# A change to a kernel

A Trainium2 kernel in Tile for eight cores. Each change is traced through the code before it is run; then its result is given, and at the end why.

## The inputs

From the reference program:

~~~python
D_MODEL = 1024
BATCH = 1
SEQ = 1024
DEPTH = 2
GRID_W = 64
CTX_LEN = 256
N_MIXERS = 4
ATT_HEADS = 8
ATT_DK = 64
ATT_DV = 2 * ATT_DK
ATT_QK_WIDTH = ATT_HEADS * 2 * ATT_DK
ATT_WIDTH = ATT_HEADS * ATT_DV
Q_BLOCK = 128
ROPE_BASE = 10000.0
CONF_WIDTH = D_MODEL
CONF_KW = 31
SC_WIDTH = D_MODEL
SC_KW = 3
POOL_WIDTH = D_MODEL
POOL_WINDOWS = (2, 4, 8, 16)
POOL_GROUP = POOL_WIDTH // len(POOL_WINDOWS)
DEEPNORM_ALPHA = (2 * DEPTH) ** 0.25
DEEPNORM_BETA = (8 * DEPTH) ** -0.25
LN_EPS = 1e-5
kernel_name = "hybrid_interleaved_diffusion_block"
_drawn_inputs = setup_float32
def setup_float32(seed: int = 0) -> dict:
    key = jax.random.key(0)
    ks = iter(jax.random.split(key, 64))
    nrm = lambda shape, s: jax.random.normal(next(ks), shape, jnp.float32) * s
    nA, nB, nC, nD = (_layers_of_kind(k) for k in range(N_MIXERS))
    D = D_MODEL
    return {
        "x": nrm((BATCH, SEQ, D), 1.0),
        "c": nrm((BATCH, D), 1.0),
        "ctx": nrm((BATCH, CTX_LEN, D), 1.0),
        "c_ctx": nrm((D,), 1.0),
        "mod_w": nrm((DEPTH, D, 3 * D), D ** -0.5),
        "mod_b": nrm((DEPTH, 3 * D), 0.02),
        "ln_g": 1.0 + nrm((DEPTH, D), 0.05),
        "ln_b": nrm((DEPTH, D), 0.02),
        "attn_w_in": nrm((nA, D, 2 * ATT_QK_WIDTH + 2 * ATT_WIDTH), D ** -0.5),
        "attn_w_out": nrm((nA, ATT_WIDTH, D), ATT_WIDTH ** -0.5 * DEEPNORM_BETA),
        "attn_lambda_q1": nrm((nA, ATT_DK), 0.1),
        "attn_lambda_k1": nrm((nA, ATT_DK), 0.1),
        "attn_lambda_q2": nrm((nA, ATT_DK), 0.1),
        "attn_lambda_k2": nrm((nA, ATT_DK), 0.1),
        "attn_subln_g": 1.0 + nrm((nA, ATT_DV), 0.05),
        "conf_w_in": nrm((nB, D, 3 * CONF_WIDTH), D ** -0.5),
        "conf_dw_w": nrm((nB, CONF_KW, CONF_WIDTH), CONF_KW ** -0.5),
        "conf_dw_b": nrm((nB, CONF_WIDTH), 0.02),
        "conf_ln_g": 1.0 + nrm((nB, CONF_WIDTH), 0.05),
        "conf_ln_b": nrm((nB, CONF_WIDTH), 0.02),
        "conf_w_out": nrm((nB, CONF_WIDTH, D), CONF_WIDTH ** -0.5 * DEEPNORM_BETA),
        "sc_w_in": nrm((nC, D, 4 * SC_WIDTH), D ** -0.5),
        "sc_conv_w": nrm((nC, SC_KW, SC_WIDTH), SC_KW ** -0.5),
        "sc_w_out": nrm((nC, SC_WIDTH, D), SC_WIDTH ** -0.5 * DEEPNORM_BETA),
        "pool_w_in": nrm((nD, D, 2 * POOL_WIDTH), D ** -0.5),
        "pool_w_group": nrm((nD, len(POOL_WINDOWS), POOL_GROUP, POOL_GROUP), POOL_GROUP ** -0.5),
        "pool_scale": 1.0 + nrm((nD, POOL_WIDTH), 0.1),
        "pool_w_out": nrm((nD, POOL_WIDTH, D), POOL_WIDTH ** -0.5 * DEEPNORM_BETA),
    }
def setup_float32(seed=0):
    import zlib
    import numpy as np
    out = dict(_drawn_inputs(seed))
    spreads = {}
    factors = {'mod_b': 5.643,
     'attn_lambda_q1': 200.0,
     'attn_lambda_q2': 45.952,
     'attn_lambda_k2': 23.464,
     'attn_subln_g': 8.0,
     'conf_dw_b': 8.0,
     'conf_ln_g': 8.0,
     'conf_ln_b': 29.984}
    for name, (base, spread) in spreads.items():
        noise = np.random.default_rng([zlib.crc32(name.encode()), seed]).standard_normal(out[name].shape)
        drawn = base * np.exp(spread * noise) if base else spread * noise
        out[name] = __import__('jax').numpy.asarray(drawn.astype(out[name].dtype))
    for name, factor in factors.items():
        out[name] = (out[name] * factor).astype(out[name].dtype)
    return out
def setup_inputs():
    return {k: jnp.asarray(v).astype(jnp.bfloat16) for k, v in setup_float32(0).items()}
~~~

## The kernel

This version passes the check below. Parts that the changes do not touch are left out, as marked.

~~~python
import math
import numpy as np
import ml_dtypes
import concourse.bass as bass
from concourse import mybir
from concourse.masks import make_identity
from concourse.libnrt import logical_to_physical_core_id, get_dma_mask_from_physical
BF = mybir.dt.bfloat16
F32 = mybir.dt.float32
AF = mybir.ActivationFunctionType
OP = mybir.AluOpType
AX = mybir.AxisListType
# ... lines 13 to 15 left out
EPS = 1e-5
# ... lines 17 to 52 left out
def kernel(tc, ins, outs):
    nc = tc.nc
    out = outs[0]
    pid = nc.partition_id()
# ... lines 57 to 60 left out
    with tc.sbuf_pool(name="sb", bufs=1) as sb, tc.sbuf_pool(name="wk", bufs=2) as wk, \
            tc.psum_pool(name="ps", bufs=1) as pp, \
            tc.manual_schedule(engines={mybir.EngineType.PE, mybir.EngineType.DVE, mybir.EngineType.Activation}):
        def S(shape, dt, name, tag=None):
            return sb.tile(shape, dt, name=name, tag=tag or name)
        def big():
            return pp.tile([128, 1024], F32, name="big", tag="big", bufs=2)
        def av(name):
            return pp.tile([128, 512], F32, name=name, tag="av", bufs=3)
        pre = [True]
        def misc(shape, dt):
            if pre[0]:
                return pp.tile(shape, dt, name="avm", tag="av", bufs=3)
            return pp.tile(shape, dt, name="misc", tag="misc", bufs=1)
        ld = nc.sync.dma_start
# ... lines 76 to 83 left out
        ld(out=xo[:], in_=ins["x"][0])
        nc.scalar.dma_start(out=ccol[:, 0:1], in_=ins["c"].rearrange("o p -> p o"))
        ld(out=ccol[:, 1:2], in_=ins["c_ctx"].rearrange("(p o) -> p o", o=1))
        nc.scalar.dma_start(out=mw0[:], in_=ins["mod_w"][0, :, 0:2048])
        ld(out=co[:], in_=ins["ctx"][0])
        ld(out=mbr[:], in_=ins["mod_b"].rearrange("l (i p) -> (l i) p", p=128))
        wact = S([1, 1], F32, "wact")
        nc.scalar.activation(wact[:], warm[0:1, 0:1], AF.Tanh)
        ident_t = S([128, 128], BF, "ident")
        make_identity(nc, ident_t[:])
        ident = ident_t[:]
# ... lines 95 to 99 left out
        def fill(n):
            fp_ = pp.tile([128, 512], F32, name="fill", tag="misc", bufs=1)
            for _ in range(n):
                nc.tensor.matmul(fp_[:], lhsT=warm[:, 0:128], rhs=warm[:], start=True, stop=True)
        fill(5)
        def fill_big(n):
            fp_ = big()
# ... lines 107 to 113 stand in the diff
        e4 = cb[:, 128:160]
        msk = cb[0:32, 160:164]
        sel = cb[0:32, 164:172]
        mm = nc.tensor.matmul
        negh = S([128, 1], F32, "negh")
        nc.gpsimd.memset(negh[:], -0.5)
        inv = S([128, 1], BF, "inv")
        nc.gpsimd.memset(inv[:], 1.0 / 1024)
        def tr(o, i, idn):
            mm(o, lhsT=i, rhs=idn, start=True, stop=True, is_transpose=True)
        xT = S([128, 8, 128], BF, "xT")
        cxT = S([128, 8, 32], BF, "cxT")
        def xtr(j):
            tps = pp.tile([128, 2, 128], BF, name="tps", tag="av", bufs=3)
            for i in range(2):
                k = 2 * j + i
                tr(tps[:, i, :], xo[:, 128 * k:128 * k + 128], ident)
            nc.vector.tensor_copy(xT[:, 2 * j:2 * j + 2, :], tps[:])
# ... lines 132 to 137 left out
        nc.vector.scalar_tensor_tensor(csl[:], cth[:], 1.0, chf[:], op0=OP.add, op1=OP.mult)
# ... lines 139 to 141 left out
        def modpart(n, mw, mps, w):
            for i in range(n):
                last = mm(mps[:, i * w:i * w + w], lhsT=mw[:, 128 * i:128 * i + 128], rhs=csl[:, 0:w], start=(i == 0), stop=True,
# ... lines 145 to 149 left out
        fill(1)
# ... lines 151 to 154 left out
        cps_ = pp.tile([128, 8, 32], BF, name="ctps", tag="av", bufs=3)
        for k in range(8):
            tr(cps_[:, k, :], co[:, 128 * k:128 * k + 128], ident[0:32, 0:32])
        nc.vector.tensor_copy(cxT[:], cps_[:])
        mbp = misc([128, 48], BF)
        tr(mbp[:], mbr[:], ident[0:48, 0:48])
# ... lines 161 to 164 left out
        fill(7)
        mcp0 = S([128, 8, 32], F32, "mcp0")
        with tc.collective(replica_groups=G, shared_outs=[xal[:], cal[:], mcp0[:]], sems=6) as cc:
            def agx(j):
                return cc.remote_dma_broadcast_einops(xall[j], xT[:, 2 * j:2 * j + 2, :], remote_sem=cc.sems[j],
# ... lines 170 to 172 left out
            n1, n2, n3 = agx(1), agx(2), agx(3)
            n4 = cc.remote_dma_broadcast_einops(cal[:], cxT[:], remote_sem=cc.sems[5], repeat="R p k f -> S p R k f")
            cc.wait_inc(cc.sems[0], n0, acquire=[xall[0]])
            fence0 = cc.wait_inc(cc.sems[4], nr, acquire=[mcp0[:]])
            cc.wait_inc(cc.sems[1], n1, acquire=[xall[1]])
            cc.wait_inc(cc.sems[2], n2, acquire=[xall[2]])
            cc.wait_inc(cc.sems[3], n3, acquire=[xall[3]])
# ... lines 180 to 187 stand in the diff
        ldl(colev, out=cb[:], in_=d_cb[:])
        ldl(colev, out=cos[:], in_=d_cos[:])
        ldl(colev, out=sin[:], in_=d_sin[:])
# ... lines 191 to 199 stand in the diff
        wci = ins["conf_w_in"][0].rearrange("(k p) n -> p k n", p=128)
        wc = [S([128, 3072], BF, f"wc{k}") for k in range(8)]
        vrow = S([33, 128], BF, "vrow")
        wcr = S([32, 128], BF, "wcr")
        ldl(fence0, out=vrow[0:8, :], in_=ins["conf_ln_g"].rearrange("o (k p) -> (o k) p", p=128))
        ldl(fence0, out=vrow[8:16, :], in_=ins["conf_ln_b"].rearrange("o (k p) -> (o k) p", p=128))
        ldl(fence0, out=vrow[16:24, :], in_=ins["ln_g"][0:1].rearrange("o (k p) -> (o k) p", p=128))
        ldl(fence0, out=vrow[24:32, :], in_=ins["ln_b"][0:1].rearrange("o (k p) -> (o k) p", p=128))
# ... lines 208 to 213 stand in the diff
            nc.vector.tensor_reduce(dst, src, axis=AX.X, op=OP.add)
            nc.vector.tensor_add(dst, dst, bias)
        def misc1(shape, dt):
            return pp.tile(shape, dt, name="misc", tag="misc", bufs=1)
        def gate_diag(l, g):
            gc = S([128, 8], F32, f"gatec{l}")
            nc.vector.tensor_scalar_mul(gc[:], g, 1.0 / ALPHA)
            gd = S([128, 8, 128], BF, f"gated{l}", "gated")
            for k in range(8):
                nc.vector.tensor_scalar_mul(gd[:, k, :], ident, gc[:, k:k + 1])
            W["gd", l] = gd
            W["gr", l] = S([128, 1024], BF, f"gater{l}", "gater")
        def gate_mm(l, h):
            ps = misc1([128, 512], F32)
            mm(ps[:], lhsT=onesb, rhs=W["gd", l][:, 4 * h:4 * h + 4, :].rearrange("p a b -> p (a b)"), start=True, stop=True)
            W["gps", l, h] = ps
        def gate_ev(l, h):
            nc.vector.tensor_copy(W["gr", l][:, 512 * h:512 * h + 512], W["gps", l, h][:])
        mc0 = S([128, 16, 2], F32, "mc0")
        modsum(mc0[:], mcp0[:].rearrange("p r (i w) -> p i w r", w=2), mbc[:, 0:16].unsqueeze(2).to_broadcast([128, 16, 2]))
        hx = [S([128, 1024], BF, f"hx{k}") for k in range(8)]
        hc = [S([128, 256], BF, f"hc{k}") for k in range(8)]
        qT = S([128, 1024], BF, "qT")
        kT = S([128, 1280], BF, "kT")
        qk0 = [big(), big()]
        qk1 = [av("qps1"), av("kps1")]
        def mod_x(k):
            xa = xall[k // 2]
            nc.vector.tensor_scalar(hx[k][:].rearrange("p (r f) -> p r f", r=8), xa[:, :, k % 2, 0:128],
                                    mc0[:, 8 + k, 0:1], mc0[:, k, 0:1], op0=OP.mult, op1=OP.add)
        def mod_c(k):
            nc.vector.tensor_scalar(hc[k][:].rearrange("p (r f) -> p r f", r=8), cal[:, :, k, :],
                                    mc0[:, 8 + k, 1:2], mc0[:, k, 1:2], op0=OP.mult, op1=OP.add)
        def proj(dst, w, h, kk):
            for k in kk:
                mm(dst[:, 0:512], lhsT=wa[w][:, k, :], rhs=hx[k][:, 512 * h:512 * h + 512], start=(k == 0), stop=(k == 7))
        qb = {}
        def evac(which, c, n=512):
            if (which, c // 512) not in qb:
                qb[which, c // 512] = tuple(wk.tile([128, 512], BF, name=nm, bufs=4) for nm in ("qb", "t1", "t2"))
            o = c % 512
            nc.scalar.copy(qb[which, c // 512][0][:, o:o + n], (qk0, qk1)[c // 512][which][:, o:o + n])
        def rope_cos(which, c, n=512, e=None):
            t, t1, _ = qb[which, c // 512]
            o = c % 512
            (e or nc.vector).tensor_tensor(out=t1[:, o:o + n], in0=t[:, o:o + n], in1=cos[:, c:c + n], op=OP.mult)
        def rope_mm(which, c, ps, n=512):
            o = c % 512
            mm(ps, lhsT=rm, rhs=qb[which, c // 512][0][:, o:o + n], start=True, stop=True)
            qb["ps", which, c] = ps
        def rope_sin(which, c, n=512):
            o = c % 512
            nc.vector.tensor_mul(qb[which, c // 512][2][:, o:o + n], qb["ps", which, c], sin[:, c:c + n])
# ... lines 267 to 290 left out
        rope_add(1, 0, 256)
        proj(qk1[1], 1, 1, (2,))
        rope_mm(1, 256, av("rk0")[:, 0:256], 256)
        rope_cos(1, 256, 256)
        rope_sin(1, 256, 256)
        rope_add(1, 256, 256)
        proj(qk1[1], 1, 1, (3,))
# ... lines 298 to 329 stand in the diff
        def rsqrt_(dst, var, eps):
            n = dst.shape[1]
            ve = wk.tile([128, 4], F32, name="ve")
            nc.vector.tensor_scalar_add(ve[:, 0:n], var, eps)
            nc.gpsimd.tensor_tensor(out=dst, in0=ve[:, 0:n], in1=negh[:].to_broadcast([128, n]), op=OP.pow)
        def fold_sg():
            sgc = S([128, 1], F32, "sgc")
            nc.vector.tensor_scalar_mul(sgc[:], sg[:], 0.8)
            nc.vector.tensor_scalar_mul(W["gr", 0][:], W["gr", 0][:], sgc[:])
        def prep_lambda():
            lpf = S([64, 2], F32, "lpf")
            nc.vector.tensor_mul(lpf[:, 0:1], lq[:, 0:1], lq[:, 1:2])
            nc.vector.tensor_mul(lpf[:, 1:2], lq[:, 2:3], lq[:, 3:4])
            W["lpf"] = lpf
        def lambda_exp(lps):
            le = S([128, 2], F32, "le")
            nc.scalar.activation(le[:], lps, AF.Exp)
            nlam = S([128, 1], F32, "nlam")
# ... lines 348 to 354 stand in the diff
            W["vcol"] = vcol
        def prep_mod1():
            mc1 = S([128, 24], F32, "mc1")
            modsum(mc1[:], mcp1[:].rearrange("p r i -> p i r"), mbc[:, 24:48])
            vcol = W["vcol"]
            acol = S([128, 8], F32, "acol")
            bcol = S([128, 8], F32, "bcol")
# ... lines 362 to 364 left out
            W["acol"], W["bcol"] = acol, bcol
            gate_diag(1, mc1[:, 16:24])
        def prep_conv():
            wrep = S([32, 4, 4, 32], BF, "wrep")
            nc.vector.tensor_tensor(out=wrep[:], in0=wcr[:].rearrange("p (g c) -> p g c", g=4).unsqueeze(2).to_broadcast([32, 4, 4, 32]),
                                    in1=msk.unsqueeze(1).unsqueeze(3).to_broadcast([32, 4, 4, 32]), op=OP.mult)
            W["wrep"] = wrep
        def prep_conv2():
            wrep = W["wrep"]
            wps = big()[:, 0:32]
            for g in range(4):
                mm(wps[:, 8 * g:8 * g + 8], lhsT=wrep[:, g].rearrange("p s c -> p (s c)"), rhs=sel, start=True, stop=True)
# ... lines 377 to 379 left out
            nc.gpsimd.tensor_tensor(out=w4[:], in0=wcol[:].unsqueeze(2).to_broadcast([128, 32, 32]),
                                    in1=e4.unsqueeze(1).to_broadcast([128, 32, 32]), op=OP.mult)
            W["w4"] = w4
        def gfold(l, key, ks, e=nc.vector):
            def f():
                w = wo if l == 0 else W["wco"]
                for k in ks:
                    e.tensor_tensor(out=w[:, k, :], in0=w[:, k, :], in1=W["gr", l][:], op=OP.mult)
            return f
        def kctx():
            kcps = av("kc")[:, 0:256]
            for k in range(8):
                mm(kcps, lhsT=wa[1][:, k, :], rhs=hc[k][:], start=(k == 0), stop=(k == 7))
            nc.vector.tensor_copy(kT[:, 1024:1280], kcps)
        wo = S([128, 8, 1024], BF, "wo")
        def gate0_part():
            gmp = misc1([128, 10], F32)
            modpart(8, mwg, gmp, 1)
            mm(gmp[:, 8:10], lhsT=onesf[0:64, :], rhs=W["lpf"][:], start=False, stop=True, skip_group_check=True)
            colg = S([128, 10], F32, "mcolg")
            nc.vector.tensor_copy(colg[:], gmp[:])
            W["colg"] = colg
            gcp = S([128, 8, 8], F32, "gcp")
            W["gcp"] = gcp
            with tc.collective(replica_groups=G, shared_outs=[gcp[:]], sems=1) as cc:
                n = cc.remote_dma_broadcast_einops(gcp[:], colg[:, 0:8], remote_sem=cc.sems[0], repeat="R p f -> S p R f")
                fence2 = cc.wait_inc(cc.sems[0], n, acquire=[gcp[:]])
# ... lines 407 to 414 stand in the diff
            gate_diag(0, g0[:])
# ... lines 416 to 425 stand in the diff
        accs = {}
        def score(s):
            qh, kt = s // 10, s % 10
            sp = big()
            ks = slice(128 * kt, 128 * kt + 128)
            for m in range(2):
                hp = slice(64 * m, 64 * m + 64)
                mm(sp[:, 512 * m:512 * m + 512], lhsT=kT[hp, ks], rhs=qT[hp, 512 * qh:512 * qh + 512], start=True, stop=True)
            p = wk.tile([128, 1024], BF, name="pexp", bufs=4)[:] if s % 12 < 4 else px[:, s % 12 - 4, :]
            nc.scalar.activation(p, sp[:], AF.Exp, scale=0.125)
            pts[s] = p
# ... lines 437 to 440 left out
        def attend(s):
            qh, kt = s // 10, s % 10
            if kt == 0:
                accs[qh] = [av(f"acc{b}") for b in range(3)]
            p = pts[s]
            for i in range(8):
                c0 = 512 * (i % 2) + 128 * (i // 2)
                mm(slot(accs[qh], i), lhsT=p[:, c0:c0 + 128], rhs=vts[kt][:], start=(kt == 0 and i in (0, 1, 6)),
                   stop=(kt == 9), skip_group_check=True)
        def NB(b):
            return 3 if b < 2 else 2
        def view(acc, b):
            return acc[b][:, 0:129 * NB(b)].rearrange("p (a c) -> p a c", c=129)
        lm = S([128, 8], F32, "lm")
# ... lines 455 to 461 stand in the diff
        def lam_mix(i, a, b):
            t0 = wk.tile([128, 128], F32, name="t0", bufs=4)
            lc = 8 * (i // 4) + i % 4
            nc.scalar.activation(t0[:], a, AF.Copy, scale=lrs[:, lc:lc + 1])
            nc.vector.scalar_tensor_tensor(oo_[:, i, :], b, lm[:, i:i + 1], t0[:], op0=OP.mult, op1=OP.add)
        def combine0():
            lr = lrs[:, 0:8]
# ... lines 469 to 471 left out
            nc.vector.tensor_scalar_mul(lm[:, 0:4], lr[:, 4:8], W["nlam"][:])
            for i in range(4):
                lam_mix(i, slot(accs[0], 2 * i)[:, 0:128], slot(accs[0], 2 * i + 1)[:, 0:128])
        def sumsq(i, act=False):
            o = oo_[:, i, :]
            jk = wk.tile([128, 128], F32, name="jk")
            if act:
# ... lines 479 to 497 stand in the diff
                    c0 = 512 * m + 128 * i
                    mm(t[:, 129 * m:129 * m + 129], lhsT=pts[10 + kt][:, c0:c0 + 128], rhs=vts[kt][:],
                       start=(kt == 0 and m == 0), stop=(kt == 9), skip_group_check=True)
        def pair_row(i):
            t = accs[1, i]
            lr2 = lrs[:, 8:16].rearrange("p (m q) -> p m q", m=2)
            nc.vector.reciprocal(lr2[:, :, i], t[:, 0:258].rearrange("p (a c) -> p a c", c=129)[:, :, 128])
            nc.vector.tensor_scalar_mul(lm[:, 4 + i:5 + i], lrs[:, 12 + i:13 + i], W["nlam"][:])
        def pair_mix(i):
            t = accs[1, i]
            lam_mix(4 + i, t[:, 0:128], t[:, 129:257])
            sumsq(4 + i)
            rsqrt_(rs[:, 4 + i:5 + i], ss[:, 4 + i:5 + i], EPS)
        def safe_attention():
            qz = S([128, 2, 128], BF, "qz", "jk0")
            nc.vector.memset(qz[:], 0.0)
            with tc.For_i(0, 8) as qt:
                for m in range(2):
                    hp = slice(64 * m, 64 * m + 64)
                    nc.vector.tensor_copy(qz[hp, m, :], qT[hp, bass.ds(qt * 128, 128)])
                ls = wk.tile([128, 4], F32, name="ls")
                mx = wk.tile([128, 4], F32, name="mxs")
                acc = av("sacc")
                for m in range(2):
                    sa, sc = big(), big()
                    q = qz[:, m, :]
                    mm(sa[:, 0:512], lhsT=q, rhs=kT[:, 0:512], start=True, stop=True)
                    mm(sa[:, 512:1024], lhsT=q, rhs=kT[:, 512:1024], start=True, stop=True)
                    mm(sc[:, 0:256], lhsT=q, rhs=kT[:, 1024:1280], start=True, stop=True)
                    nc.vector.tensor_reduce(mx[:, 0:1], sa[:], axis=AX.X, op=OP.max)
                    nc.vector.tensor_reduce(mx[:, 1:2], sc[:, 0:256], axis=AX.X, op=OP.max)
                    nc.vector.tensor_tensor(out=mx[:, 2:3], in0=mx[:, 0:1], in1=mx[:, 1:2], op=OP.max)
                    nc.vector.tensor_scalar_mul(mx[:, 3:4], mx[:, 2:3], -0.125)
                    pa = wk.tile([128, 1024], BF, name="pa", tag="pexp", bufs=4)
                    pb = wk.tile([128, 1024], BF, name="pb", tag="pexp", bufs=4)
                    nc.scalar.activation(pa[:], sa[:], AF.Exp, scale=0.125, bias=mx[:, 3:4])
                    nc.scalar.activation(pb[:, 0:256], sc[:, 0:256], AF.Exp, scale=0.125, bias=mx[:, 3:4])
                    for k2 in range(5):
                        tpp = misc([128, 2, 128], BF)
                        for i in range(2):
                            kt = 2 * k2 + i
                            tr(tpp[:, i, :], pa[:, 128 * kt:128 * kt + 128] if kt < 8 else pb[:, 128 * (kt - 8):128 * (kt - 8) + 128], ident)
                        pT = wk.tile([128, 2, 128], BF, name="pT", tag="t1", bufs=4)
                        nc.vector.tensor_copy(pT[:], tpp[:])
                        for i in range(2):
                            mm(acc[:, 256 * m:256 * m + 129], lhsT=pT[:, i, :], rhs=vts[2 * k2 + i][:],
                               start=(k2 == 0 and i == 0), stop=(k2 == 4 and i == 1))
                    nc.vector.reciprocal(ls[:, m:m + 1], acc[:, 256 * m + 128:256 * m + 129])
                nc.vector.tensor_mul(ls[:, 2:3], ls[:, 1:2], W["nlam"][:])
                t0 = wk.tile([128, 128], F32, name="st0", tag="t0", bufs=4)
                nc.vector.tensor_scalar_mul(t0[:], acc[:, 0:128], ls[:, 0:1])
                oo = wk.tile([128, 128], F32, name="so", tag="t0", bufs=4)
                nc.vector.scalar_tensor_tensor(oo[:], acc[:, 256:384], ls[:, 2:3], t0[:], op0=OP.mult, op1=OP.add)
                jk = wk.tile([128, 128], F32, name="sjk", tag="jk")
# ... lines 552 to 564 stand in the diff
        proj(qk1[1], 1, 1, range(4, 8))
        for k in range(1, 8):
# ... lines 567 to 612 stand in the diff
        gate_ev(0, 0)
        score(16)
        score(17)
        attend(6)
        gate_mm(0, 1)
        attend(7)
        gate_ev(0, 1)
# ... lines 620 to 698 stand in the diff
            n1 = cc.remote_dma_broadcast_einops(mcp1[:], col1[:], remote_sem=cc.sems[1], repeat="R p f -> S p R f")
            fence3 = cc.wait_inc(cc.sems[0], n, acquire=[yA[:]])
# ... lines 701 to 710 stand in the diff
        g1r = S([128, 1024], BF, "ln_g1", "cos")
        b1r = S([128, 1024], BF, "ln_b1", "sin")
        ldl(fence3, out=g1r[:], in_=ins["ln_g"][1].partition_broadcast(128))
        ldl(fence3, out=b1r[:], in_=ins["ln_b"][1].partition_broadcast(128))
        GR = ((0, 512), (512, 384), (896, 128))
        xps = [av(f"xp{g}") for g in range(3)]
        for ps, (c0, n) in zip(xps, GR):
            mm(ps[:, 0:n], lhsT=ident, rhs=xo[:, c0:c0 + n], start=True, stop=False)
        prep_conv2()
# ... lines 720 to 726 stand in the diff
        nc.vector.memset(u4[:, :, 0:16], 0.0)
        nc.vector.memset(u4[:, :, 1036:1056], 0.0)
# ... lines 729 to 735 stand in the diff
        for h in range(2):
            mm(W["gps1"][h], lhsT=onesb, rhs=W["gd", 1][:, 4 * h:4 * h + 4, :].rearrange("p a b -> p (a b)"),
               start=True, stop=True)
        fill(4)
        mv0 = S([128, 2], F32, "mv0")
        nc.vector.bn_aggr(mv0[:], st0[:])
        nmu0 = S([128, 1], F32, "nmu0")
        rst0 = S([128, 1], F32, "rst0")
        rsqrt_(rst0[:], mv0[:, 1:2], EPS / (ALPHA * ALPHA))
# ... lines 745 to 747 left out
        nc.vector.tensor_scalar(xc[1][:, 0:384], xps[1][:, 0:384], mv0[:, 0:1], None, op0=OP.subtract)
        nc.scalar.activation(xc[1][:, 384:512], xps[2][:, 0:128], AF.Identity, bias=nmu0[:])
        dg0 = S([128, 128], BF, "dg0")
        nc.vector.tensor_scalar_mul(dg0[:], ident, rst0[:])
        h1 = [S([128, 128], BF, f"h1_{k}") for k in range(8)]
        tbm = misc1([128, 512], F32)
        tb = {0: tps2[0][:, 0:128], 1: tps2[0][:, 128:256], 2: tbm[:, 0:128], 3: tbm[:, 128:256],
              6: tbm[:, 256:384], 7: tbm[:, 384:512], 4: xps[2][:, 0:128], 5: xps[2][:, 128:256]}
        for k in tb:
            mm(tb[k], lhsT=xc[k // 4][:, 128 * (k % 4):128 * (k % 4) + 128],
               rhs=dg0[:], start=(k in (0, 2, 4)), stop=True, skip_group_check=True)
        for k in range(8):
            if (k // 2) % 2:
                nc.scalar.activation(h1[k][:], tb[k], AF.Identity, scale=acol[:, k:k + 1], bias=bcol[:, k:k + 1])
            else:
                nc.vector.tensor_scalar(h1[k][:], tb[k], acol[:, k:k + 1], bcol[:, k:k + 1], op0=OP.mult, op1=OP.add)
        for h in range(2):
            nc.vector.tensor_copy(W["gr", 1][:, 512 * h:512 * h + 512], W["gps1"][h])
# ... lines 766 to 768 left out
        nc.gpsimd.tensor_tensor(out=x1[:], in0=x1[:], in1=g0r[:], op=OP.mult)
        nc.gpsimd.tensor_tensor(out=x1[:], in0=x1[:], in1=b0r[:], op=OP.add)
        uT = S([128, 8, 128], BF, "uT", "hx2")
        for j in range(2):
            gg = av("gg")
            gas = (av("ga0"), av("ga1"))
            for dst, base, ii in ((gg, 1024, (0, 1, 2, 3)), (gas[0], 0, (0, 1)), (gas[1], 0, (2, 3))):
                for k in range(8):
                    for i in ii:
                        c0 = base + 128 * (4 * j + i)
                        mm(dst[:, 128 * (i - ii[0]):128 * (i - ii[0]) + 128], lhsT=wc[k][:, c0:c0 + 128], rhs=h1[k][:],
# ... lines 780 to 782 left out
            for e in range(2):
                nc.vector.scalar_tensor_tensor(uT[:, 4 * j + 2 * e:4 * j + 2 * e + 2, :].rearrange("p a b -> p (a b)"),
                                               th[:, 256 * e:256 * e + 256], 1.0, gas[e][:, 0:256], op0=OP.add, op1=OP.mult)
# ... lines 786 to 792 left out
        gfold(1, 1, range(8))()
        zs = S([128, 8, 128], BF, "zs", "hx3")
        for j in range(2):
            gg = av("zz")
            for i in range(4):
                c0 = 2048 + 128 * (4 * j + i)
                for k in range(8):
                    mm(gg[:, 128 * i:128 * i + 128], lhsT=wc[k][:, c0:c0 + 128], rhs=h1[k][:], start=(k == 0), stop=(k == 7))
            nc.scalar.activation(zs[:, 4 * j:4 * j + 4, :].rearrange("p a b -> p (a b)"), gg[:], AF.Silu)
        cv = S([128, 8, 128], BF, "cv", "hx4")
        sq = S([128, 8, 128], BF, "sq", "hx6")
        stp = misc1([128, 8, 2], F32)
        def stats(hs):
            for k in range(hs.start, hs.stop):
                for a, src in enumerate((cv, sq)):
                    mm(stp[:, k, a:a + 1], lhsT=src[:, k, :], rhs=inv[:], start=(k == 0 and a == 0), stop=True,
                       skip_group_check=True)
        prev = None
        for t0_, n in ((0, 512), (512, 384), (896, 128)):
            cps = av("conv")
            for j in range(8):
                for g in range(4):
                    mm(cps[32 * g:32 * g + 32, 0:n], lhsT=w4[:, 8 * g + j, :], rhs=u4[:, g, t0_ + 4 * j:t0_ + 4 * j + n],
                       start=(j == 0), stop=(j == 7), tile_position=(0, 32 * g), skip_group_check=True)
            if prev is not None and prev.start == 0:
# ... lines 818 to 836 left out
        nc.vector.tensor_reduce(me[:], sta[:].rearrange("p r a -> p a r"), axis=AX.X, op=OP.add)
        meb = S([128, 1], BF, "meb")
        nc.scalar.copy(meb[:], me[:, 0:1])
        nm2 = S([128, 1], F32, "nm2")
        nc.vector.scalar_tensor_tensor(nm2[:], me[:, 0:1], -1.0, me[:, 0:1], op0=OP.mult, op1=OP.mult)
        va = S([128, 1], F32, "va")
        nc.vector.scalar_tensor_tensor(va[:], me[:, 1:2], EPS, nm2[:], op0=OP.add, op1=OP.add)
        rst = S([128, 1], BF, "rst")
        nc.gpsimd.tensor_tensor(out=rst[:], in0=va[:], in1=negh[:], op=OP.pow)
# ... lines 846 to 853 stand in the diff
        for ps, (c0, n) in zip(fps, GR):
            mm(ps[:, 0:n], lhsT=ident, rhs=x1[:, c0:c0 + n], start=True, stop=False)
        parts = (0, 1, 2, 4, 6, 8)
        bc = [t[:].unsqueeze(1) for t in bst]
        def sub_(a, b):
            nc.vector.tensor_sub(n1[:, a:b, :], ct[:, a:b, :], bc[0].to_broadcast([128, b - a, 128]))
        def mul_(a, b):
            nc.vector.tensor_mul(n1[:, a:b, :], n1[:, a:b, :], bc[1].to_broadcast([128, b - a, 128]))
            for k in range(a, b):
                nc.scalar.activation(thv[:, k, :], n1[:, k, :], AF.Silu, scale=vcol[:, k:k + 1], bias=vcol[:, 8 + k:9 + k])
        def gate_(a, b):
            nc.vector.tensor_mul(y2[:, a:b, :], thv[:, a:b, :], zs[:, a:b, :])
        sub_(0, 2)
        sub_(2, 4)
        mm(bps[1][:, 0:128], lhsT=rst[:].to_broadcast([128, 128]), rhs=ident, start=True, stop=True)
        nc.scalar.copy(bst[1][:], bps[1][:, 0:128])
        fill(4)
# ... lines 871 to 881 left out
        for kk in ((0,), (1,), (2, 3), (4, 5, 6, 7)):
            for ps, (c0, n) in zip(fps, GR):
                for k in kk:
                    mm(ps[:, 0:n], lhsT=y2[:, k, :], rhs=wco[:, k, c0:c0 + n], start=False, stop=(k == 7))
        st1 = S([128, 3, 6], F32, "st1")
        for g, (ps, (c0, n)) in enumerate(zip(fps, GR)):
            nc.vector.bn_stats(st1[:, g, :], ps[:, 0:n])
# ... lines 889 to 891 left out
        rsqrt_(rst1[:], mv1[:, 1:2], EPS / (ALPHA * ALPHA))
# ... lines 893 to 897 left out
        nc.vector.scalar_tensor_tensor(tf[:], fps[0][:], mv1[:, 0:1], g1r[:, 0:512], op0=OP.subtract, op1=OP.mult)
        nc.scalar.activation(xh[:, 0:384], fps[1][:, 0:384], AF.Identity, bias=nmu1[:])
        nc.scalar.activation(xh[:, 384:512], fps[2][:, 0:128], AF.Identity, bias=nmu1[:])
        for q in range(2):
            cs = slice(256 * q, 256 * q + 256)
            nc.scalar.activation(xh[:, cs], xh[:, cs], AF.Copy, scale=rst1[:])
            nc.vector.scalar_tensor_tensor(xf[:, cs], tf[:, cs], rst1[:], b1r[:, cs], op0=OP.mult, op1=OP.add)
# ... lines 905 to 911 left out
        with tc.collective(replica_groups=G, shared_outs=[wo[:]], sems=NP) as cc:
            for arm in tc.SwitchCoreId([mybir.EngineType.Pool], n=128):
# ... lines 914 to 917 left out
                if me_ == 0:
                    cc.wait_entry_barrier(synchronizes=[wo[:]])
                    tot = sum(bin(get_dma_mask_from_physical(logical_to_physical_core_id(base + r), ph)).count("1")
                              for r in range(1, 8))
                    for i in range(NP):
                        cc.wait_inc(cc.sems[i], tot, acquire=[wo[:, :, CW * i:CW * i + CW]])
                else:
                    for i in range(NP):
                        cs = slice(CW * i, CW * i + CW)
                        cc.remote_dma(wo[:, me_, cs], xf[:, cs], remote_sem=cc.sems[i], pid=ph % 8,
                                      routing_id=arm.pa.rid, dma_engine_mask=msk_)
        for c0, n in ((0, 256), (256, 256), (512, 512)):
            nc.scalar.dma_start(out=out[0, 0:128, c0:c0 + n], in_=xf[:, c0:c0 + n])
        for i in range(NP):
            cs = slice(CW * i, CW * i + CW)
            nc.sync.dma_start(out=out[0, 128:1024, cs].rearrange("(r p) f -> p r f", p=128), in_=wo[:, 1:8, cs])
~~~

## The check

Each version is built for the chip and then run in the instruction-level simulator with its race detector on. The run must end, and the outputs must be finite and agree with the reference within bounds. A version can fail by a data race, a semaphore race, a deadlock, NaN or inf, wrong values, a read of memory that it has not written, or a refusal by the build. The simulator fills memory that was never written with NaN and refuses most reads of bytes that still belong to an earlier tile. Tile gives a tile its slot at its first write; tiles of one tag take their slots in the order in which the code first writes them, while other ready work may be reordered; a deadlock over slots is found when the kernel is built. The race detector takes semaphore waits and drains, with what follows from them, as order. Queue order serves between TensorE's matmuls and transposes, except in the row-tile case below; on another engine it does not order a compute instruction's write after an earlier compute instruction's read, whatever the distance. It also counts as data races, when nothing orders them, two engines on one PSUM bank and 32-partition quadrant, reads included; two matmuls from different row tiles of one tiling mode into one bank and quadrant; and two Pool instructions in which different Q7 cores both read or both write the same 16 partitions, the cores being counted from each operand's start partition. A wait on an engine's compute instruction covers its earlier compute instructions. Most reads of SBUF or PSUM bytes last written under another tensor's name are refused, padding included.

## Change 1, to the kernel above

~~~diff
--- before.py
+++ after.py
@@ -107,7 +107,7 @@
             for _ in range(n):
                 nc.tensor.matmul(fp_[:, 0:512], lhsT=warm[:, 0:128], rhs=warm[:], start=True, stop=True)
         wi = ins["attn_w_in"][0].rearrange("(k p) n -> p k n", p=128)
-        wvz = S([128, 8, 256], BF, "wvz")
+        wv = S([128, 8, 128], BF, "wv")
         wa = [S([128, 8, 128], BF, f"wa{j}") for j in range(2)]
         ld(out=wa[0][:], in_=wi[:, :, bass.ds(pid * 128, 128)])
         rm = cb[:, 0:128]
@@ -180,8 +180,15 @@
             fence1 = cc.wait_inc(cc.sems[5], n4, acquire=[cal[:]])
         def after(inst, fence):
             tc.add_manual_dep(inst.ins, fence.ins.name, mybir.DependencyInfo(mybir.DependencyClass.Sync, mybir.DependencyReason.DATA))
+        chain = []
         def ldl(fence, **kw):
-            after(nc.sync.dma_start(**kw), fence)
+            d = nc.sync.dma_start(**kw)
+            if fence is not None:
+                after(d, fence)
+            if chain:
+                tc.add_manual_dep(d.ins, chain[-1].ins.name,
+                                  mybir.DependencyInfo(mybir.DependencyClass.NoSync, mybir.DependencyReason.SCHED_ONLY))
+            chain.append(d)
         cos = S([128, 1024], BF, "cos")
         sin = S([128, 1024], BF, "sin")
         ldl(colev, out=wa[1][:], in_=wi[:, :, bass.ds(pid * 128 + 1024, 128)])
@@ -191,9 +198,8 @@
         mwg = S([128, 1024], BF, "mwg", "mw")
         lq = S([64, 4], BF, "lq")
         sg = S([128, 1], BF, "sg")
-        ldl(fence0, out=wvz[:, :, 0:128], in_=wi[:, :, bass.ds(pid * 128 + 2048, 128)])
+        ldl(fence0, out=wv[:], in_=wi[:, :, bass.ds(pid * 128 + 2048, 128)])
         ldl(fence0, out=mwg[:], in_=ins["mod_w"][0, :, 2048:3072])
-        ldl(fence0, out=wvz[:, :, 128:256], in_=wi[:, :, bass.ds(pid * 128 + 3072, 128)])
         for j, n in enumerate(["attn_lambda_q1", "attn_lambda_k1", "attn_lambda_q2", "attn_lambda_k2"]):
             ldl(fence0, out=lq[:, j:j + 1], in_=ins[n].rearrange("o p -> p o"))
         ldl(fence0, out=sg[:], in_=ins["attn_subln_g"].rearrange("o p -> p o"))
@@ -208,6 +214,8 @@
         ldl(fence0, out=vrow[32:33, :], in_=ins["conf_dw_b"][:])
         nc.vector.memset(wcr[:], 0.0)
         ldl(fence0, out=wcr[0:31, :], in_=ins["conf_dw_w"][0])
+        for k in range(2):
+            ldl(fence0, out=wc[k][:], in_=wci[:, k, :])
         W = {}
         rowb = [S([128, 1024], BF, f"{nm}0") for nm in ("ln_g", "ln_b")]
         def modsum(dst, src, bias):
@@ -298,32 +306,32 @@
         vts = [S([128, 129], BF, f"vt{t}") for t in range(10)]
         for t in range(10):
             nc.gpsimd.memset(vts[t][:, 128:129], 1.0)
-        gz = S([128, 8, 128], F32, "gz")
         def pv_mm(t, ps):
             for k in range(8):
-                mm(ps, lhsT=hx[k][:, 128 * t:128 * t + 128], rhs=wvz[:, k, 0:128], start=(k == 0), stop=(k == 7))
+                mm(ps, lhsT=hx[k][:, 128 * t:128 * t + 128], rhs=wv[:, k, :], start=(k == 0), stop=(k == 7))
             W["pv", t] = ps
         def pv_ev(t):
             nc.vector.tensor_copy(vts[t][:, 0:128], W["pv", t])
         def pv(t, ps=None):
             pv_mm(t, misc1([128, 128], F32)[:] if ps is None else ps)
             pv_ev(t)
-        def pz_mm(t, ps):
-            for i in range(2):
+        hxo = S([128, 8, 128], BF, "hxo")
+        def mod_own(ks):
+            for k in ks:
+                nc.vector.tensor_scalar(hxo[:, k, :], xT[:, k, :], mc0[:, 8 + k, 0:1], mc0[:, k, 0:1], op0=OP.mult, op1=OP.add)
+        zs1 = S([128, 8, 128], BF, "zs1")
+        def z_mm(h0, ps):
+            for h in range(4):
                 for k in range(8):
-                    mm(ps[:, i, :], lhsT=hx[k][:, 128 * (t + i):128 * (t + i) + 128], rhs=wvz[:, k, 128:256],
+                    mm(ps[:, 128 * h:128 * h + 128], lhsT=W["wz", k][:, 128 * (h0 + h):128 * (h0 + h) + 128], rhs=hxo[:, k, :],
                        start=(k == 0), stop=(k == 7))
-        def pz_gz(t, ps):
-            nc.scalar.activation(gz[:, t:t + 2, :], ps, AF.Silu)
-        def pz(t, ps=None):
-            ps = misc1([128, 2, 128], F32)[:] if ps is None else ps
-            pz_mm(t, ps)
-            pz_gz(t, ps)
+        def z_ev(h0, ps):
+            nc.scalar.activation(zs1[:, h0:h0 + 4, :].rearrange("p a b -> p (a b)"), ps, AF.Silu)
         def vctx():
             ps = misc1([128, 256], F32)
             for i in range(2):
                 for k in range(8):
-                    mm(ps[:, 128 * i:128 * i + 128], lhsT=hc[k][:, 128 * i:128 * i + 128], rhs=wvz[:, k, 0:128],
+                    mm(ps[:, 128 * i:128 * i + 128], lhsT=hc[k][:, 128 * i:128 * i + 128], rhs=wv[:, k, :],
                        start=(k == 0), stop=(k == 7))
             for i in range(2):
                 nc.vector.tensor_copy(vts[8 + i][:, 0:128], ps[:, 128 * i:128 * i + 128])
@@ -348,7 +356,7 @@
             nc.vector.scalar_tensor_tensor(nlam[:], le[:, 1:2], -0.2, le[:, 0:1], op0=OP.add, op1=OP.subtract)
             W["nlam"] = nlam
         def prep_vec():
-            vps = pp.tile([128, 2048], BF, name="vps", tag="big", bufs=2)[:, 0:33]
+            vps = misc1([128, 33], BF)[:]
             tr(vps, vrow[:], ident[0:33, 0:33])
             vcol = S([128, 33], F32, "vcol")
             nc.vector.tensor_copy(vcol[:], vps)
@@ -407,8 +415,13 @@
             ldl(fence2, out=wo[:], in_=ins["attn_w_out"][0].rearrange("(k p) n -> p k n", p=128))
             mw1 = W["mw1"] = S([128, 3072], BF, "mw1", "mw")
             ldl(fence2, out=mw1[:], in_=ins["mod_w"][1])
-            for k in range(6):
-                ldl(fence2, out=wc[k][:], in_=wci[:, k, :])
+            ldl(fence2, out=wc[2][:], in_=wci[:, 2, :])
+        def load_wz():
+            for k in range(8):
+                w = W["wz", k] = S([128, 1024], BF, f"wz{k}", f"hx{k}")
+                ldl(None, out=w[:], in_=wi[:, k, 3072:4096])
+            for k in range(3, 5):
+                ldl(None, out=wc[k][:], in_=wci[:, k, :])
         def gate0_sum():
             g0 = S([128, 8], F32, "g0")
             modsum(g0[:], W["gcp"][:].rearrange("p r i -> p i r"), mbc[:, 16:24])
@@ -416,10 +429,9 @@
         pre[0] = False
         yT = S([128, 8, 128], BF, "yT")
         lrs = S([128, 16], F32, "lrs")
-        og = S([128, 8, 128], BF, "og")
         rs = S([128, 8], F32, "rs")
         dg = S([128, 8, 128], BF, "dg")
-        oo_ = S([128, 8, 128], F32, "oo")
+        oo_ = S([128, 8, 128], BF, "oo")
         ss = S([128, 8], F32, "ss")
         px = S([128, 8, 1024], BF, "px", "xal")
         pts = {}
@@ -455,7 +467,7 @@
         def diag_dg(i):
             nc.vector.tensor_scalar_mul(dg[:, i, :], ident, rs[:, i:i + 1])
         def diag_t(i, ps):
-            mm(ps, lhsT=og[:, i, :], rhs=dg[:, i, :], start=True, stop=True)
+            mm(ps, lhsT=oo_[:, i, :], rhs=dg[:, i, :], start=True, stop=True)
         def load_silu():
             t = wk.tile([1, 1], F32, name="wact2")
             nc.scalar.activation(t[:], warm[0:1, 0:1], AF.Silu)
@@ -479,19 +491,14 @@
                 nc.scalar.activation(jk[:], o, AF.Square, scale=1.0 / math.sqrt(128.0), accum_out=ss[:, i:i + 1])
             else:
                 nc.vector.scalar_tensor_tensor(jk[:], o, 1.0 / 128, o, op0=OP.mult, op1=OP.mult, accum_out=ss[:, i:i + 1])
-        def gated(i, e):
-            e.tensor_tensor(out=og[:, i, :], in0=oo_[:, i, :], in1=gz[:, i, :], op=OP.mult)
-        def post0g():
-            for i in range(4):
-                gated(i, nc.gpsimd)
         def post0c_mm():
             W["pt"] = misc1([128, 512], F32)
             for i in range(4):
                 diag_t(i, W["pt"][:, 128 * i:128 * i + 128])
         def post0c_ev():
-            nc.vector.tensor_copy(yT[:, 0:4, :].rearrange("p a b -> p (a b)"), W["pt"][:])
+            nc.scalar.copy(yT[:, 0:4, :].rearrange("p a b -> p (a b)"), W["pt"][:])
         def pair_av(i):
-            t = av(f"accp{i}")[:] if i < 3 else big()[:, 0:512]
+            t = av(f"accp{i}")[:] if i > 1 else big()[:, 0:512]
             accs[1, i] = t
             for kt in range(10):
                 for m in range(2):
@@ -552,13 +559,12 @@
                 nc.vector.scalar_tensor_tensor(jk[:], oo[:], 1.0 / 128, oo[:], op0=OP.mult, op1=OP.mult, accum_out=ls[:, 3:4])
                 rr = wk.tile([128, 4], F32, name="srs")
                 rsqrt_(rr[:, 0:1], ls[:, 3:4], EPS)
-                nc.vector.scalar_tensor_tensor(og[:, bass.ds(qt, 1), :].rearrange("p a b -> p (a b)"), oo[:], rr[:, 0:1],
-                                               gz[:, bass.ds(qt, 1), :].rearrange("p a b -> p (a b)"), op0=OP.mult, op1=OP.mult)
+                nc.vector.tensor_scalar_mul(oo_[:, bass.ds(qt, 1), :].rearrange("p a b -> p (a b)"), oo[:], rr[:, 0:1])
             for i in (6, 7):
                 nc.vector.tensor_copy(dg[:, i, :], ident)
             tp = misc([128, 6, 128], BF)
             for i in range(6):
-                tr(tp[:, i, :], og[:, i, :], ident)
+                tr(tp[:, i, :], oo_[:, i, :], ident)
             nc.vector.tensor_copy(yT[:, 0:6, :], tp[:])
         score(0)
         score(1)
@@ -567,46 +573,48 @@
             mod_c(k)
         prep_lambda()
         evac(1, 512)
+        score(2)
+        score(3)
         pv_mm(0, misc1([128, 128], F32)[:])
         rope_mm(1, 512, av("rk1")[:])
         rope_cos(1, 512, e=nc.gpsimd)
         pv_ev(0)
-        score(2)
-        score(3)
         pv_mm(1, misc1([128, 128], F32)[:])
         rope_sin(1, 512)
         rope_add(1, 512)
         pv_ev(1)
+        score(4)
+        score(5)
         kctx()
         gate0_part()
-        score(4)
-        score(5)
-        pv(2)
-        pv(3, av("pv3")[:, 0:128])
         rope_mm(0, 512, av("rq1")[:])
         rope_sin(0, 512)
         rope_add(0, 512)
         score(6)
         score(7)
+        pv(2)
+        pv(3, av("pv3")[:, 0:128])
+        score(8)
+        score(9)
         pv(4)
         attend(0)
         prep_conv()
-        score(8)
-        score(9)
-        pv(5)
         lambda_exp(W["colg"][:, 8:10])
-        attend(1)
         score(10)
         score(11)
+        pv(5)
+        attend(1)
+        mod_own(range(4))
+        score(12)
+        score(13)
         pv(6)
         gate0_sum()
         attend(2)
-        score(12)
-        score(13)
-        pv(7)
         attend(3)
         score(14)
         score(15)
+        pv(7)
+        load_wz()
         attend(4)
         gate_mm(0, 0)
         attend(5)
@@ -620,79 +628,71 @@
         fold_sg()
         score(18)
         score(19)
+        load_silu()
         vctx()
+        mod_own(range(4, 8))
         gfold(0, 0, (0,))()
-        load_silu()
         gfold(0, 0, (1,))()
+        gfold(0, 0, (2,))()
         gfold(0, 0, (3,), nc.gpsimd)()
         gfold(0, 0, (4,), nc.gpsimd)()
+        pair_av(0)
         attend(8)
-        gfold(0, 0, (2,))()
         attend(9)
         combine0()
-        pz(0)
         for i in range(4):
             sumsq(i, True)
-        rsqrt_(rs[:, 0:4], ss[:, 0:4], EPS)
-        pz(2, big()[:, 0:256].rearrange("p (a b) -> p a b", a=2))
-        post0g()
-        pair_av(0)
+        pair_av(1)
         prep_vec()
         pair_row(0)
-        for i in range(4):
+        pair_mix(0)
+        rsqrt_(rs[:, 0:4], ss[:, 0:4], EPS)
+        pair_row(1)
+        pair_mix(1)
+        for i in range(5):
             diag_dg(i)
-        pair_mix(0)
+        pair_av(2)
         post0c_mm()
-        pair_av(1)
-        pair_row(1)
         post0c_ev()
-        pair_mix(1)
-        pair_av(2)
         pair_row(2)
         pair_mix(2)
-        diag_dg(4)
         pair_av(3)
-        zp = big()
+        zp = (av("zp0"),)
         pair_row(3)
         diag_dg(5)
         inr = S([128, 16], F32, "inr")
         nc.vector.tensor_scalar(inr[:], lrs[:], LR_HI, None, op0=OP.is_lt)
         cnt = S([128, 1], F32, "cnt")
         nc.vector.scalar_tensor_tensor(inr[:], lrs[:], LR_LO, inr[:], op0=OP.is_gt, op1=OP.mult, accum_out=cnt[:])
-        pz4 = misc1([128, 2, 128], F32)
-        pz_mm(4, pz4)
-        gps = zp[0:1, 512:513]
+        pair_mix(3)
+        z_mm(0, zp[0])
+        gps = big()[0:1, 0:1]
         mm(gps, lhsT=cnt[:], rhs=onesf[:, 0:1], start=True, stop=True)
-        pz6 = zp[:, 0:256].rearrange("p (a b) -> p a b", a=2)
-        pz_mm(6, pz6)
-        pair_mix(3)
-        pz_gz(4, pz4[:])
         flag = S([1, 1], mybir.dt.int32, "flag")
         nc.scalar.copy(flag[:], gps)
-        pz_gz(6, pz6)
-        gated(4, nc.vector)
-        gated(5, nc.vector)
-        diag_dg(6)
         ta = misc1([128, 256], F32)
         for i in (4, 5):
             diag_t(i, ta[:, 128 * (i - 4):128 * (i - 4) + 128])
-        gated(6, nc.vector)
-        gated(7, nc.vector)
+        diag_dg(6)
+        nc.scalar.copy(yT[:, 4:6, :].rearrange("p a b -> p (a b)"), ta[:])
+        z_ev(0, zp[0][:])
         diag_dg(7)
-        nc.vector.tensor_copy(yT[:, 4:6, :].rearrange("p a b -> p (a b)"), ta[:])
         fv = nc.values_load(flag[0:1, 0:1], min_val=0, max_val=NSUM)
         with tc.If(fv < NSUM):
             safe_attention()
-        tb_ = av("tb")
+        tb_ = misc1([128, 256], F32)
         for i in (6, 7):
             diag_t(i, tb_[:, 128 * (i - 6):128 * (i - 6) + 128])
-        nc.vector.tensor_copy(yT[:, 6:8, :].rearrange("p a b -> p (a b)"), tb_[:, 0:256])
-        m1p = misc1([128, 24], F32)
+        nc.vector.tensor_copy(yT[:, 6:8, :].rearrange("p a b -> p (a b)"), tb_[:])
+        m1p = big()[:, 0:24]
         modpart(24, W["mw1"], m1p, 1)
         col1 = S([128, 24], F32, "mcol1")
-        nc.vector.tensor_copy(col1[:], m1p[:])
+        nc.vector.tensor_copy(col1[:], m1p)
         mcp1 = S([128, 8, 24], F32, "mcp1")
         load_silu()
+        zp1 = big()
+        z_mm(4, zp1[:, 0:512])
+        z_ev(4, zp1[:, 0:512])
         yA = S([128, 8, 128], BF, "yA", "xT")
         with tc.collective(replica_groups=G, shared_outs=[yA[:], mcp1[:]], sems=2) as cc:
             n = cc.remote_dma_broadcast_einops(yA[:], yT[:], remote_sem=cc.sems[0], rearrange="R p S f -> S p R f")
@@ -701,10 +701,10 @@
             cc.wait_inc(cc.sems[1], n1, acquire=[mcp1[:]])
         u4 = S([128, 4, 1056], BF, "u4", "mw")
         g0r, b0r = rowb
+        for k in (5, 6, 7):
+            ldl(fence3, out=wc[k][:], in_=wci[:, k, :])
         for t, nm in zip(rowb, ("ln_g", "ln_b")):
             ldl(fence3, out=t[:], in_=ins[nm][0].partition_broadcast(128))
-        for k in (6, 7):
-            ldl(fence3, out=wc[k][:], in_=wci[:, k, :])
         wco = S([128, 8, 1024], BF, "wco", "xal")
         ldl(fence3, out=wco[:], in_=ins["conf_w_out"][0].rearrange("(k p) n -> p k n", p=128))
         W["wco"] = wco
@@ -720,7 +720,10 @@
         gfold(0, 0, (5,))()
         gfold(0, 0, (6,))()
         gfold(0, 0, (7,))()
-        fill(4)
+        yz = S([128, 8, 128], BF, "yz")
+        for k in (0, 2, 4, 6):
+            nc.vector.tensor_mul(yz[:, k:k + 2, :], yA[:, k:k + 2, :], zs1[:, k:k + 2, :])
+        fill(2)
         prep_mod1()
         acol, bcol = W["acol"], W["bcol"]
         vcol, w4 = W["vcol"], W["w4"]
@@ -729,7 +732,7 @@
         st0 = S([128, 3, 6], F32, "st0")
         for g, (ps, (c0, n)) in enumerate(zip(xps, GR)):
             for k in range(8):
-                mm(ps[:, 0:n], lhsT=yA[:, k, :], rhs=wo[:, k, c0:c0 + n], start=False, stop=(k == 7))
+                mm(ps[:, 0:n], lhsT=yz[:, k, :], rhs=wo[:, k, c0:c0 + n], start=False, stop=(k == 7))
             nc.vector.bn_stats(st0[:, g, :], ps[:, 0:n])
         tps2 = [big(), big()]
         W["gps1"] = tps2[1][:, 0:512], tps2[1][:, 512:1024]
@@ -846,8 +849,8 @@
         bps = [misc1([128, 128], F32), big()]
         bst = [S([128, 128], BF, f"bst{a}") for a in range(2)]
         y2 = S([128, 8, 128], BF, "y2", "hx7")
-        n1 = S([128, 8, 128], BF, "n1", "wvz")
-        thv = S([128, 8, 128], BF, "thv", "gz")
+        n1 = S([128, 8, 128], BF, "n1", "wv")
+        thv = S([128, 8, 128], BF, "thv")
         fps = [av(f"fp{g}") for g in range(3)]
         mm(bps[0][:], lhsT=meb[:].to_broadcast([128, 128]), rhs=ident, start=True, stop=True)
         nc.scalar.copy(bst[0][:], bps[0][:])
~~~

### Trace

1. Hunks in order.
   - `wvz` [128,8,256] becomes `wv` [128,8,128].
   - `ldl` chains each SP load to the previous one with a NoSync edge, and accepts no fence.
   - The second `wvz` load goes. `wc[0..1]` load under `fence0`, `wc[2]` under `fence2`, 3 and 4 in `load_wz`, and 5 to 7 under `fence3`.
   - `gz`, `pz*`, `og` and `gated` go. `hxo`, `zs1`, `mod_own`, `z_mm`, `z_ev` and `wz{k}` (tags `hx{k}`) arrive.
   - `prep_vec` moves from `big` to `misc`. `oo_` becomes BF and feeds `diag_t`.
   - `pair_av` 0 and 1 use `big`; 2 and 3 use `av`.
   - The attention order changes. `tb_` becomes misc, while `m1p` and `zp1` become `big`.
   - `yz = yA * zs1` feeds the output projection. `n1` takes tag `wv`, and `thv` its own tag.

2. Is the gate still the same function? Before, `og` was `oo_*gz` for this core's head over all tokens. Now core S loads `wz[k]` = rows 128k.., columns 3072:4096, which is all heads. `z_mm` gives [z column in head h, own token] from `lhsT=wz[k][:, 128*(h0+h)...]` and `rhs=hxo[:, k, :]`. The exchange `"R p S f -> S p R f"` puts head R's dim p for own token f at `yA[p,R,f]`. `zs1[p,h,f]` has the same indices, and gating commutes with the per-token scale `rs`. `fold_sg` scales `wo` rows by p as before. The values agree.

3. Is `hxo` equal to the own block of `hx`? `mod_x` uses `mc0[:, 8+k, 0:1]` and `mc0[:, k, 0:1]`; `mod_own` uses the same two columns on `xT`, the source that `agx` broadcasts. All k are covered: 0–3 after `attend(1)`, 4–7 after `vctx`. Both precede `z_mm(0)`.

4. `yA` has tag `xT`, and `mod_own` is a later reader of that slot. The last reads, `mod_own(range(4, 8))`, stand in DVE order well before the collective listing `shared_outs=[yA[:], mcp1[:]]`. The slot's release includes them. No reader of `xT` follows.

5. Can `wz` overwrite `hx` early? The last `hx` readers are `pv(7)`'s matmuls, issued before `load_wz()`; `vctx` reads `hc`. The eight loads therefore wait for PE work that depends on none of them. The next tenants (`uT` hx2, `zs` hx3, `cv` hx4, `sq` hx6, `y2` hx7) are first written after `z_mm(4)`, the last `wz` reader. This closes for the printed tags.

6. Does the SP chain form a cycle? Its order is `wa[1]`/`cb`, the fence0 loads, `wc[0,1]`, then `wo`, `mw1`, `wc[2]` (fence2), then `wz0..7`, `wc[3,4]`, then the fence3 loads. `mw1` waits for the readers of `mwg`, which are `modpart` in `gate0_part`. `fence2` needs `colg`, which needs fence0 loads (`mwg`, `lq`) and `csl`. `wz` needs `pv(7)`, whose operands are `wv` and `hx`. `fence3` needs `yT`. Each wait points to earlier work. The edges stay on one queue and stand for no data, so completion order is not assumed; data readers get their own waits.

7. Score operands in the new order. `score(2)`/`(3)` read `kT` 256:512, written by `rope_add(1, 256, 256)`. `score(4)` follows `rope_add(1, 512)`. `score(8)`/`(9)` follow `kctx()`, which writes 1024:1280. `score(10)` follows `rope_add(0, 512)`. None reads ahead of its writer.

8. Probability slots. Steps 0–3 and 12–15 use the four `pexp` slots; 4–11 use `px` 0–7; 16–19 use `px` 0–3. `score(12)` and `(13)` overwrite s=0 and 1, after `attend(0)` and `attend(1)`. `(14)`/`(15)` follow `attend(3)`. `(16)`/`(17)` follow `attend(5)`; `(18)`/`(19)` follow `attend(7)`. Each holds under PE program order with tile waits.

9. PSUM slots. `av` order: rk1, kc, rq1, pv3, acc0–2, accp2, accp3, zp0. `attend(0)` needs slots freed by DVE copies traced before it. accp2, accp3 and zp0 need acc0–2, freed by `combine0`, traced before `pair_av(2)`.
   `big` order after score 19: accp0, accp1, gps, m1p, zp1, with the safe path's tiles between gps and m1p. accp0 waits for the exp of score 18 and accp1 for 19. gps takes accp0's slot, freed by `pair_mix(0)`; m1p takes accp1's, freed by `pair_mix(1)`; zp1 takes gps's, freed by the `flag` copy. The release precedes the taker on every row.
   `misc`, one slot: vctx, prep_vec, pt, ta, tb_. Each is copied out before the next first write. No cycle appears.

10. `pair_av(0)` before `attend(8)`: it reads `pts[10..19]` and `vts[0..9]`; `score(19)` and `vctx()` precede it. Its `[128,512]` slice needs 258 columns, one bank.

11. `z_mm` raises `start` at k=0 for each h in one bank, clearing the bits of the whole bank. Group h finishes before h+1 starts, and data is not cleared (the Trainium skill, PSUM page), so finished columns stay. Should `prep_vec`'s odd count of 33 matter? That page says only the half-word after the last element is zeroed, and only 33 columns are read.

12. `dg` order: `range(5)` needs `rs` 0–3 and rs4 from `pair_mix(0)`; `diag_dg(5)` follows `pair_mix(1)`, 6 follows `pair_mix(2)`, 7 follows `pair_mix(3)`. `oo_` in BF rounds where `og` formerly did; its sums go to F32 `ss`. In `safe_attention` `tr` takes BF into a BF tile, which is legal.

13. Space per partition: removed are wvz 4, gz 4, og 2, oo 4 KiB; added are wv 2, hxo 2, zs1 2, oo 2, yz 2, thv 2. The total falls 2 KiB; `wz` shares the `hx` tags.

14. Removed names `wvz`, `gz` and `og` have no printed reader left. The body of `modpart` is partly left out; its visible slicing accepts the AP `m1p`.

15. Weighing: no fault was found. The riskiest access is the `wz` load into live `hx` slots, closed by the slots' release, which waits for `pv(7)`'s reads. Next is `yA` over `xT`, closed by step 4. The remaining doubt is numerical margin and the edge type `SCHED_ONLY`. The version is expected to pass.

Verdict before the run: it passes the check (chance of passing: 83 in 100).

### Result

The version passed the check.

## Why change 1 passed

A near version deadlocked:

~~~text
concourse.bass_interp.DeadlockException: Deadlock detected!
Tile big_1034 (needed by I-1014, BassTileConditionalBlock from kernel.py::673) is waiting for a slot of tag 'big' (without tag= or offset=, a tile's tag is its name) of pool 'ps' (bufs=2); only 1 of that tag's slots is held (by big_942), but this control-flow block can't start until as many are free as its body uses.
If the tiles on a line above must be live at the same time, raise bufs= for their tag or give some of them another tag.
Core 0, ins I-1155, InstMatmult from kernel.py::463 deadlocked waiting for instruction I-1144, InstTensorCopy from kernel.py::557 to complete in instruction I-1155
[cut]
~~~

From that version to this one:

~~~diff
--- before.py
+++ after.py
@@ -181,6 +181,13 @@
         def after(inst, fence):
             tc.add_manual_dep(inst.ins, fence.ins.name, mybir.DependencyInfo(mybir.DependencyClass.Sync, mybir.DependencyReason.DATA))
+        chain = []
         def ldl(fence, **kw):
-            after(nc.sync.dma_start(**kw), fence)
+            d = nc.sync.dma_start(**kw)
+            if fence is not None:
+                after(d, fence)
+            if chain:
+                tc.add_manual_dep(d.ins, chain[-1].ins.name,
+                                  mybir.DependencyInfo(mybir.DependencyClass.NoSync, mybir.DependencyReason.SCHED_ONLY))
+            chain.append(d)
         cos = S([128, 1024], BF, "cos")
         sin = S([128, 1024], BF, "sin")
@@ -413,7 +420,7 @@
             for k in range(8):
                 w = W["wz", k] = S([128, 1024], BF, f"wz{k}", f"hx{k}")
-                ld(out=w[:], in_=wi[:, k, 3072:4096])
+                ldl(None, out=w[:], in_=wi[:, k, 3072:4096])
             for k in range(3, 5):
-                ld(out=wc[k][:], in_=wci[:, k, :])
+                ldl(None, out=wc[k][:], in_=wci[:, k, :])
         def gate0_sum():
             g0 = S([128, 8], F32, "g0")
@@ -627,4 +634,5 @@
         gfold(0, 0, (0,))()
         gfold(0, 0, (1,))()
+        gfold(0, 0, (2,))()
         gfold(0, 0, (3,), nc.gpsimd)()
         gfold(0, 0, (4,), nc.gpsimd)()
@@ -650,5 +658,5 @@
         pair_mix(2)
         pair_av(3)
-        zp = (av("zp0"), big())
+        zp = (av("zp0"),)
         pair_row(3)
         diag_dg(5)
@@ -659,5 +667,5 @@
         pair_mix(3)
         z_mm(0, zp[0])
-        gps = zp[1][0:1, 512:513]
+        gps = big()[0:1, 0:1]
         mm(gps, lhsT=cnt[:], rhs=onesf[:, 0:1], start=True, stop=True)
         flag = S([1, 1], mybir.dt.int32, "flag")
@@ -683,6 +691,7 @@
         mcp1 = S([128, 8, 24], F32, "mcp1")
         load_silu()
-        z_mm(4, zp[1][:, 0:512])
-        z_ev(4, zp[1][:, 0:512])
+        zp1 = big()
+        z_mm(4, zp1[:, 0:512])
+        z_ev(4, zp1[:, 0:512])
         yA = S([128, 8, 128], BF, "yA", "xT")
         with tc.collective(replica_groups=G, shared_outs=[yA[:], mcp1[:]], sems=2) as cc:
~~~

The weakest point is the `big` tag (bufs=2) around `tc.If(fv < NSUM)`. `safe_attention` calls `sa, sc = big(), big()`, and the message states the rule: the block "can't start until as many are free as its body uses".

In the near version `zp = (av("zp0"), big())` served twice. `gps = zp[1][0:1, 512:513]` was written before the block and `z_mm(4, zp[1][:, 0:512])` wrote the same tile after it. That tile is the only one of tag `big` with uses on both sides of the block, so it is the message's `big_942`; it kept its slot across the block; the block needed it free, and its last use stood behind the block. The message reports one slot held and a block unable to start.

Here `gps = big()[0:1, 0:1]` is a tile of its own. Its last reader is `nc.scalar.copy(flag[:], gps)`, before `values_load`. `zp1 = big()` is first written after the block, as is `m1p = big()[:, 0:24]`. The accp0 and accp1 tiles end with `pair_mix(0)` and `pair_mix(1)`. Both slots are therefore free when the block starts.

The same diff also chains the SP loads, moves `wz` and `wc[3..4]` onto `ldl(None, ...)` and adds `gfold(0, 0, (2,))()`; the printed message names the slot and a matmul that waits for a copy, and none of these.

On a chip. No chip run of this version is shown, and a pass in the simulator leaves that open.

The trace in hindsight. Step 9 decided it: its `big` order has gps released by the `flag` copy and m1p and zp1 taken later. It did not state that the block needs both slots free at once, and merely put the safe path's tiles "between gps and m1p". It also errs in "m1p takes accp1's, freed by `pair_mix(1)`; zp1 takes gps's": the safe path's tiles come between, so neither handover is direct. Its `av` and `misc` lists leave out the safe path's `sacc`, `tpp` and `tp`, which need a slot of those tags too, and `rq1` is freed by the multiply in `rope_sin`, not by a copy. Step 12's "rounds where `og` formerly did" is not exact: `og` was rounded after the gate and `oo_` is rounded before it, and `zs1` and `yz` are BF as well, where `gz` was F32. Step 15's riskiest access, `wz` over `hx`, is not where the near version broke. Step 13's total is right: 14 KiB removed (wvz 4 + gz 4 + og 2 + oo 4 = 14), 12 added, so 2 KiB less. Step 14 relied on the unprinted part of `modpart`. The pass settles the `SCHED_ONLY` and numerical doubts for the simulator only.

To carry over. When a change moves a PSUM tile's uses around a Tile `If`, count the slots of each tag that the body uses and check that tiles of that tag written before the block and used after it, but not in the body, leave that many free.
